# mLSTM and attention block, then two modulated convolution, attention and feed-forward layers

A Trainium2 kernel in raw Bass, and a series of changes to it. Each change is traced through the code, then its result is given.

SP streams the weights through a ring of three `raw` slots, ACT rounds each chunk into `hi`, and DVE or Pool subtracts to get `lo`; PE then multiplies high and low parts in three products per tile into PSUM groups that alternate between two bank pairs. `hi_done`, `lo_done_v`, `lo_done_p` and `mm_done` count chunks and order the ring, while `group_free0` and `group_free1` hand the PSUM groups back. Separate banks with `bank{i}_full` and `bank{i}_free` carry rotary rotations, attention scores, head outputs and column sums. In each of the two layers DVE runs convolution taps, rope, softmax, gating and residual updates, while ACT evaluates exponentials, tanh and SiLU and makes high parts. Modulation vectors for the layers are accumulated piece by piece in `ada_piece`, summed by PE through bank 2 and stored in `modT` by `ada_columns`.

## The inputs

The reference program's inputs, by name, type and shape:

~~~text
x: float32 [1, 256, 1024]
positions: int32 [1, 256]
g_mix_pre: float32 [1, 1024]
w_in: float32 [1, 1024, 3080]
b_igate: float32 [1, 4]
b_fgate: float32 [1, 4]
g_mlstm_out: float32 [1, 512]
w_out: float32 [1, 1024, 1024]
g_mix_post: float32 [1, 1024]
g_mlp_pre: float32 [1, 1024]
w_up: float32 [1, 1024, 4096]
w_down: float32 [1, 4096, 1024]
g_mlp_post: float32 [1, 1024]
c_2: float32 [1, 1024]
positions_2: int32 [1, 256]
ada_w_2: float32 [2, 1024, 6144]
ada_b_2: float32 [2, 6144]
norm1_g_2: float32 [2, 1024]
w_in_2: float32 [2, 1024, 4608]
lambda_q1_2: float32 [2, 64]
lambda_k1_2: float32 [2, 64]
lambda_q2_2: float32 [2, 64]
lambda_k2_2: float32 [2, 64]
subln_g_2: float32 [2, 128]
w_attn_o_2: float32 [2, 512, 1024]
dw_conv_w_2: float32 [2, 31, 1, 512]
dw_conv_b_2: float32 [2, 512]
conv_ln_g_2: float32 [2, 512]
conv_ln_b_2: float32 [2, 512]
w_conv_o_2: float32 [2, 512, 1024]
w_out_2: float32 [2, 1024, 1024]
norm2_g_2: float32 [2, 1024]
w_ffn_in_2: float32 [2, 1024, 5632]
w_ffn_out_2: float32 [2, 2816, 1024]
final_g_2: float32 [1024]
~~~

## The kernel

This version passes the check below. Parts that the changes do not touch are left out, as marked.

~~~python
from contextlib import ExitStack
import numpy as np
import concourse.bass as bass
from concourse import mybir
F32 = mybir.dt.float32
F32R = mybir.dt.float32r
I32 = mybir.dt.int32
ALU = mybir.AluOpType
ACT = mybir.ActivationFunctionType
AX = mybir.AxisListType
P = 128
S = 256
TT = S // P
D = 1024
KD = D // P
GF = 512
GT = GF // P
CK = 4
RING = 3
LEAD = 2
EPS = 1e-6
EPS_SUB = 1e-5
QK = 64
SCALE = QK ** -0.5
ATTN_HEADS = 4
FAR = 3e38
TAPS_BEFORE, ROPE_AT, TAPS_AFTER = (11, 11, 9, 7, 9, 7), ("", "", "q", "", "k", ""), (0, 0, 2, 3, 2, 3)
TAPS_PER_UNIT = 10
CONV_END = 5
UNITS = 8
TAPS = 31
MH = 4
LAYERS = 2
MODS = 48
ADA_GROUPS = MODS // GT
ADA_K = 2
ADA_RING = 4
ADA_P = KD // ADA_K
LAMBDA_INIT = [0.8 - 0.6 * float(np.exp(-0.3 * l)) for l in range(LAYERS)]
MAGIC = 1.5 * 2.0 ** 23
TWO_PI = (6.28125, 0.0019350051879882812, 3.0199157663446332e-07)
PI = float(np.float32(np.pi))
BEFORE_PI = 3.1415925
C_ID, C_ROT, C_ONE = 0, P, 2 * P
C_ADD, C_MUL, C_FREQ = 3 * P, 6 * P, 9 * P
C_ALL = 9 * P + 1
# ... lines 47 to 70 left out
    def __init__(self):
        self.n = {}
    def __call__(self, name, by=1):
        self.n[name] = self.n.get(name, 0) + by
        return self.n[name]
    def seen(self, name):
        return self.n.get(name, 0)
class Own:
    def __init__(self, eng, sem, steps):
        self.eng, self.sem, self.steps, self.n, self.last = eng, sem, steps, Tally(), None
    def __call__(self, ins, name=None, value=None):
# ... lines 82 to 84 left out
        return self.last[1]
    def settle(self):
        self.eng.wait_ge(self.sem(self.last[0]), self.last[1])
def plan(t):
    chunks, groups = [], {}
    def group(name, w, cols, tiles, start=0):
        _, ids = groups.setdefault(name, (len(groups), []))
        for k in range(start, tiles, CK):
# ... lines 93 to 110 left out
    for l in range(LAYERS):
# ... lines 112 to 120 left out
        for n in range(11):
            group((l, "ffn", n), t["w_ffn_in_2"][l], [(n * 256, 256), (2816 + n * 256, 256)], KD)
        for n in range(2):
            group((l, "down", n), t["w_ffn_out_2"][l], [(n * GF, GF)], 22)
    return chunks, groups
def two_blocks(nc, t, consts, out):
    chunks, groups = plan(t)
    NCH = len(chunks)
    first = {name: ids[0] for name, (_, ids) in groups.items()}
    pieces = LAYERS * ADA_GROUPS * ADA_P
    windows = [(range(groups[("out", 0)][1][1], first[(0, "in", 3)]),
                lambda c: 1.0 if c < first[("up", 0)] else 1.1 if c < first[("down", 0)] else 1.75),
               (range(first[(0, "attn", 0)], first[(1, "in", 3)]),
                lambda c: 0.5 if c < first[(0, "ffn", 0)] else 1.05 if c < first[(0, "down", 0)] else 1.75)]
    ada_pos, ada_at = [], {}
    for l, (window, share) in enumerate(windows):
        until = np.cumsum([share(c) for c in window[:-2]])
        for j in range(ADA_GROUPS * ADA_P):
            ada_pos.append(window[int(np.searchsorted(until, (j + 0.5) / (ADA_GROUPS * ADA_P) * until[-1]))])
            if j % ADA_P == ADA_P - 1:
                ada_at[ada_pos[-1] + 1] = (l, j // ADA_P)
    by_pool = set()
    for l in range(LAYERS):
        by_pool |= set(range(first[(l, "in", 1)], first[(l, "conv", 0)], 2))
    by_pool |= set(range(first[(0, "attn", 0)], first[(0, "down", 0)], 4))
    low_done, made = [], {"lo_done_v": 0, "lo_done_p": 0}
    for c in range(NCH):
        name = "lo_done_p" if c in by_pool else "lo_done_v"
        made[name] += 1
        low_done.append((name, made[name]))
    pack, srcs = {}, [
        ("g_mix_pre", t["g_mix_pre"][0], KD), ("g_mlstm", t["g_mlstm_out"][0], MH), ("g_mix_post", t["g_mix_post"][0], KD),
# ... lines 153 to 157 left out
    NROW = 0
# ... lines 159 to 161 left out
    NMOD = LAYERS * MODS
# ... lines 163 to 166 left out
    with ExitStack() as ctx:
        def sb(name, shape, dt=F32, on=ctx):
            return on.enter_context(nc.sbuf_tensor(name, shape, dt))
        def ps(name, shape):
            return ctx.enter_context(nc.psum_tensor(name, shape, F32))
        sems = {}
        def sem(name):
            if name not in sems:
                sems[name] = nc.alloc_semaphore(name)
            return sems[name]
# ... lines 177 to 187 left out
        act_lo = sb("act_lo", [P, KD, S], F32R)
        hf = sb("hf", [P, 4, S])
        sq = sb("sq", [P, KD, S])
        rstd = sb("rstd", [P, 2, S])
        tabs = sb("tabs", [P, 2, 2 * S])
        parT = sb("parT", [P, NROW])
        adabT = sb("adabT", [P, NMOD])
        modT = sb("modT", [P, NMOD])
        convw = sb("convw", [P, LAYERS * GT, TAPS])
        ca = sb("ca", [P, 2, KD])
        cols = sb("cols", [P, 40])
        small = sb("small", [P, 24])
        nlam = sb("nlam", [P, LAYERS])
        mixA = ExitStack()
        qk1 = sb("qk1", [P, KD, S], on=mixA)
        v1 = sb("v1", [P, TT, GF], on=mixA)
        early = ExitStack()
# ... lines 205 to 259 left out
        ones = cst[:, C_ONE:C_ONE + P]
        def pcols(name):
            at, _, tiles = pack[name]
            return parT[:, at:at + tiles]
        def banks(name):
            g = groups[name][0]
            return mm[:, 2 * (g % 2):2 * (g % 2) + 2, :]
        def tile_of(src, f):
            return src[:, f // 2, (f % 2) * S:(f % 2) * S + S]
        def freed(name):
            g = groups[name][0]
            return f"group_free{g % 2}", g // 2 + 1
        fill_at = {0: 0, 2: 1}
        ahead_of_norm = [("out", 1), ("down", 1)] + [(l, stage, 1) for l in range(LAYERS) for stage in ("out", "down")]
        todoA = [(("in", 2), 1)] + [(("in", g), j) for g in (3, 4, 5) for j in range(2)]
        def todoB(l):
            return [((l, "in", g), j) for g in (5, 6, 7, 8) for j in range(2)]
        def out_chunks(l):
            return sorted(groups[(l, "out", 0)][1] + groups[(l, "out", 1)][1])
        block = ctx.enter_context(nc.Block())
        @block.sync
        def _(sp):
# ... lines 282 to 290 left out
            for c, (nk, parts) in enumerate(chunks):
                while j < pieces and ada_pos[j] + 3 == c:
# ... lines 293 to 295 left out
                    src = t["ada_w_2"][i // ADA_GROUPS, k * P:(k + ADA_K) * P, i % ADA_GROUPS * GF:(i % ADA_GROUPS + 1) * GF]
                    sp.dma_start(ada_raw[:, j % ADA_RING], src.rearrange("(k p) f -> p k f", p=P)).then_inc(sem(f"ada_loaded{j % ADA_RING}"), 16)
                    j += 1
                if c >= RING:
                    name, value = low_done[c - RING]
                    sp.wait_ge(sem(name), value)
                for at, w, src in parts:
                    sp.dma_start(raw[:, c % RING, 0:nk, at:at + w], src).then_inc(sem(f"raw_loaded{c % RING}"), 16)
            for i in range(4):
                sp.wait_ge(sem("out_ready"), i + 1)
# ... lines 306 to 310 left out
        def _(pe):
# ... lines 312 to 318 left out
            def full(ins, i):
                ins.then_inc(sem(f"bank{i}_full"), 1)
            def wait(name, by=1):
                pe.wait_ge(sem(name), n(name, by))
            def tile_products(b0, slot, kk, k, tiles, a_hi, a_lo, ends):
# ... lines 324 to 330 left out
                return ins
            def chunk(name, j, a_hi, a_lo, token_major=False, ready=None, per=1):
                g, ids = groups[name]
                c = ids[j]
                nk = chunks[c][0]
                if j == 0 and g >= 2:
                    pe.wait_ge(sem(f"group_free{g % 2}"), g // 2)
                pe.wait_ge(sem(low_done[c][0]), low_done[c][1])
                w_hi, w_lo = hi[:, c % RING], lo[:, c % RING]
                b0 = 2 * (g % 2)
                for kk in range(nk):
                    k = CK * j + kk
                    if ready and k % per == 0:
                        wait(ready)
                    ends = j == len(ids) - 1 and kk == nk - 1
                    if token_major:
                        for tt in range(TT):
                            tok = slice(tt * P, tt * P + P)
                            for i, (a, w) in enumerate(((a_hi, w_hi), (a_lo, w_hi), (a_hi, w_lo))):
                                ins = pe.matmul(mm[:, b0 + tt, :], a[:, k, tok], w[:, kk, :], start=(k == 0 and i == 0),
                                                stop=(ends and i == 2), skip_group_check=True)
                    elif not (name in ahead_of_norm and j == len(ids) - 1):
                        ins = tile_products(b0, c % RING, kk, k, range(GT), a_hi, a_lo, ends)
                if name in ahead_of_norm and j == len(ids) - 1:
                    for pair in range(2):
                        for kk in range(nk):
                            ins = tile_products(b0, c % RING, kk, CK * j + kk, (2 * pair, 2 * pair + 1), a_hi, a_lo, kk == nk - 1)
                        if pair == 0:
                            ins.then_inc(sem("half_done"), 1)
                ins.then_inc(sem("mm_done"), 1)
                if c in ada_at:
                    l, q = ada_at[c]
                    i = l * ADA_GROUPS + q
                    pe.wait_ge(sem("ada_used"), (i + 1) * ADA_P)
                    full(pe.matmul(bank(2)[:], ones, ada_acc[:, i % 2, :], start=True, stop=True), 2)
            def product(name, a_hi, a_lo, **kw):
                for j in range(len(groups[name][1])):
                    chunk(name, j, a_hi, a_lo, **kw)
            def sum_squares():
                bank("a")
                for pair in range(KD // 2):
                    wait("sq_ready")
                    for k in (2 * pair, 2 * pair + 1):
                        ins = pe.matmul(pa[:, 0:S], ones, sq[:, k, :], start=(k == 0), stop=(k == KD - 1))
                full(ins, "a")
            def rope(qk, names="qk"):
                for name in names:
                    for j in range(2):
                        i = 2 * j
                        k = (0 if name == "q" else 4) + 2 * j
                        full(pe.matmul(bank(i)[:], rot, qk[:, k:k + 2, :], start=True, stop=True), i)
            def scores(qk, u):
                b = bank(0)
                r = slice(QK * (u % 2), QK * (u % 2) + QK)
                q, k = qk[r, u // 2, :], qk[r, 4 + u // 2, :]
                pe.matmul(b[:, 0:P], q[:, 0:P], k[:, 0:P], start=True, stop=True)
                full(pe.matmul(b[:, P:3 * P], q[:, P:S], k, start=True, stop=True), 0)
# ... lines 388 to 417 left out
            sum_squares()
            pe.wait_ge(sem("params_loaded"), 16 * (2 + len(srcs[::2])))
            pe.wait_ge(sem("more_params_loaded"), 16 * len(srcs[1::2]))
            b = bank(0)
            pe.transpose(b[:, 0:NROW], rows[0:NROW, :], ident[0:NROW, 0:NROW])
# ... lines 423 to 430 left out
            chunk(("in", 1), 0, act_hi, act_lo)
            pe.wait_ge(sem(freed(("in", 0))[0]), freed(("in", 0))[1])
            rope(qk1, "q")
            chunk(("in", 1), 1, act_hi, act_lo)
# ... lines 435 to 440 left out
            full(ins, 2)
            pe.wait_ge(sem(freed(("in", 1))[0]), freed(("in", 1))[1])
            rope(qk1, "k")
            chunk(("in", 2), 0, act_hi, act_lo, token_major=True)
# ... lines 445 to 448 left out
            for i in range(UNITS + 1):
# ... lines 450 to 457 left out
                if u == 0:
                    pe.wait_ge(sem(freed(("in", 2))[0]), freed(("in", 2))[1])
                if u >= 0:
                    apply_v(ptA[:, u % 2, :], v1, u * QK, QK, QK * (u % 2), u % 2 == 1)
# ... lines 462 to 466 left out
            for g in (3, 4):
                pe.wait_ge(sem(freed(("in", g))[0]), freed(("in", g))[1])
            def m_scores(h):
                full(pe.matmul(bank(1)[:], ident[0:4, h:h + 1].to_broadcast([4, P]), gate[:, 2:4, :], start=True, stop=True), 1)
# ... lines 471 to 498 left out
            for g in range(8):
                product(("up", g), act_hi, act_lo, ready="act_ready" if g == 0 else None)
            product(("down", 0), u_hi, u_lo, ready="u_ready", per=4)
            product(("down", 1), u_hi, u_lo)
            for _ in range(2):
                sum_squares()
            for l in range(LAYERS):
                product((l, "in", 3), act_hi, act_lo, ready="act_ready")
                for g in (4, 0):
                    product((l, "in", g), act_hi, act_lo)
                chunk((l, "in", 1), 0, act_hi, act_lo)
                pe.wait_ge(sem(freed((l, "in", 0))[0]), freed((l, "in", 0))[1])
                rope(qk2, "q")
                chunk((l, "in", 1), 1, act_hi, act_lo)
                chunk((l, "in", 2), 0, act_hi, act_lo, token_major=True)
                pe.wait_ge(sem(freed((l, "in", 1))[0]), freed((l, "in", 1))[1])
                rope(qk2, "k")
                chunk((l, "in", 2), 1, act_hi, act_lo, token_major=True)
                wait("rope_done", 4)
                scores(qk2, 0)
                for i in range(UNITS + 2):
                    if i == CONV_END + 2:
                        wait("csq_ready")
                        b = bank("a")
                        for k in range(GT):
                            ins = pe.matmul(b[:, 0:S], ones, csq[:, k, :], start=(k == 0), stop=(k == GT - 1))
                        full(ins, "a")
                    if i < UNITS:
# ... lines 527 to 537 left out
                    if i % 2 == 0 and i >= 2:
                        if i == 2:
                            pe.wait_ge(sem(freed((l, "in", 2))[0]), freed((l, "in", 2))[1])
                        apply_v(ptB, v2, (i // 2 - 1) * P, P, 0, True)
                    if i % 2 == 1 and i < UNITS:
# ... lines 543 to 565 left out
        def _(act):
            a = Own(act, sem, "act_step")
            n = Tally()
            def wait(name, by=1):
                act.wait_ge(sem(name), n(name, by))
            def full(i):
                wait(f"bank{i}_full")
                return pa if i == "a" else pv[i]
            def split(c):
                if c >= NCH:
                    return
                act.wait_ge(sem(f"raw_loaded{c % RING}"), landed[c])
                if c >= RING:
                    act.wait_ge(sem("mm_done"), c - RING + 1)
                nk = chunks[c][0]
                a(act.activation(hi[:, c % RING, 0:nk, :], raw[:, c % RING, 0:nk, :], ACT.Copy), "hi_done")
            def steps(name):
                for c in groups[name][1]:
                    split(c + LEAD)
            def complete(name):
                act.wait_ge(sem("mm_done"), groups[name][1][-1] + 1)
                return banks(name)
            def evacuate(name, dst, func=ACT.Copy, scale=1.0):
                a(act.activation(dst, complete(name), func, scale=scale), *freed(name))
            loaded = [None]
            def log_tables():
                if loaded[0] != "log":
                    act.preload_act_table_set("natural_log_exp_and_others")
                loaded[0] = "log"
            def other(func):
                loaded[0] = None
                return func
# ... lines 598 to 603 left out
            def squares_of_x(ready="x_ready"):
                log_tables()
                for pair in range(KD // 2):
                    wait(ready)
                    k = slice(2 * pair, 2 * pair + 2)
                    a(act.activation(sq[:, k, :], x[:, k, :], ACT.Square), "sq_ready")
            def high_of_norm(src, shift=None):
                for k in range(KD):
                    wait("hf_ready")
                    bias = shift[:, k:k + 1] if shift is not None else 0.0
                    a(act.activation(act_hi[:, k, :], src(k), ACT.Identity, bias=bias), "act_hi_ready")
            def high(src, dst, ready, done, scale=1.0):
                wait(ready)
                a(act.activation(dst, src, ACT.Copy, scale=scale), done)
# ... lines 618 to 623 left out
            def take_turned(pt):
                a(act.activation(pt, full(1)[:, 0:3 * P], ACT.Copy), "bank1_free")
# ... lines 626 to 724 left out
            for l in range(LAYERS):
# ... lines 726 to 738 left out
                for i in range(UNITS + 2):
# ... lines 740 to 746 left out
                    if i == CONV_END + 1:
                        wait("centred")
                        a(act.activation(csq[:, :, :], cacc[:, :, :], ACT.Square), "csq_ready")
                    if i % 2 == 0 and i >= 2:
                        wait("o_f32_ready")
                        a(act.activation(sq[:, 0, :], oB[:], ACT.Square), "hsq_ready")
                    if i == CONV_END + 2:
                        rstd_from(GF, 1, 1)
                        for k in range(GT + 1):
                            if k < GT:
                                wait("ln_ready")
                                silu_at = a(act.activation(csq[:, k, :], cacc[:, k, :], other(ACT.Silu), bias=pcols(("lnb", l))[:, k:k + 1]), "uc_f32_ready")
                            if k:
                                act.wait_ge(sem("uc_f32_ready"), silu_at - (k < GT))
                                a(act.activation(uc_hi[:, k - 1, :], csq[:, k - 1, :], ACT.Copy), "uc_hi_ready")
                    if i % 2 == 1 and i < UNITS:
                        take_turned(ptB[:])
                    if i % 2 == 1 and i >= 3:
                        h = (i - 3) // 2
                        rstd_from(P, 1, h % 2)
                    if i < UNITS and j == 1:
                        g = name[2] - 5
                        evacuate(name, gates[:, 4 * g:4 * g + 4, :], other(ACT.Tanh), 0.5)
                        log_tables()
                    if i % 2 == 1 and i >= 3:
                        high(hf[:, h % 2, :], o_hi[:, h, :], "on_ready", "o_hi_ready")
                for half in range(2):
                    steps((l, "attn", half))
                    for pair in (2 * half, 2 * half + 1):
                        k = slice(2 * pair, 2 * pair + 2)
                        high(gates[:, k, :], act_hi[:, k, :], "mixed_ready", "mixed_hi_ready", scale=0.5)
                for c in out_chunks(l):
                    split(c + LEAD)
                squares_of_x()
                rstd_from(D, 0, 0)
                high_of_norm(lambda k: hf[:, k % 4, :], shift=modT[:, l * MODS + 3 * KD:l * MODS + 4 * KD])
                for g in range(11):
                    steps((l, "ffn", g))
                    a(act.activation(sq[:, 0:2, :], complete((l, "ffn", g))[:, 0, :], other(ACT.Silu)), "silu_gate_ready")
                    high(sq[:, 4:6, :], u_hi[:, 2 * g:2 * g + 2, :], "u_f32_ready", "u_hi_ready")
                for half in range(2):
                    steps((l, "down", half))
            squares_of_x()
            rstd_from(D, 0, 1)
        @block.gpsimd
        def _(pool):
            p = Own(pool, sem, "pool_step")
            def split(c):
                if c not in by_pool:
                    return
                pool.wait_ge(sem("hi_done"), c + 1)
                nk = chunks[c][0]
                p(pool.tensor_tensor(lo[:, c % RING, 0:nk, :], raw[:, c % RING, 0:nk, :], hi[:, c % RING, 0:nk, :].bitcast(F32),
                                     ALU.subtract), "lo_done_p")
# ... lines 801 to 812 left out
        def _(dve):
            v = Own(dve, sem, "dve_step")
            n = Tally()
            def wait(name, by=1):
                dve.wait_ge(sem(name), n(name, by))
            def full(i):
                wait(f"bank{i}_full")
                return pv[i]
            def link(ins, name=None, value=None):
                v(ins, name, value)
                v.settle()
            def split(c):
                if c >= NCH or c in by_pool:
                    return
                dve.wait_ge(sem("hi_done"), c + 1)
                nk = chunks[c][0]
                v(dve.tensor_tensor(lo[:, c % RING, 0:nk, :], raw[:, c % RING, 0:nk, :], hi[:, c % RING, 0:nk, :].bitcast(F32),
                                    ALU.subtract), "lo_done_v")
            def ada_columns(c):
                if c not in ada_at:
                    return
                l, q = ada_at[c]
                b = full(2)
                m = hf[:, 0:2, :].rearrange("p a (b c) -> p (a b) c", b=2)
                link(dve.tensor_tensor(m, b[:].rearrange("p (f j) -> p f j", f=GT), ident.unsqueeze(1).to_broadcast([P, GT, P]), ALU.mult), "bank2_free")
                link(dve.tensor_reduce(small[:, 10:14], m, AX.X, ALU.add))
                mc = slice(l * MODS + q * GT, l * MODS + q * GT + GT)
                link(dve.tensor_tensor(modT[:, mc], small[:, 10:14], adabT[:, mc], ALU.add))
            def ada_piece(j):
# ... lines 842 to 844 left out
                for kk in range(ADA_K):
# ... lines 846 to 850 left out
                    else:
                        link(dve.scalar_tensor_tensor(out=acc, in0=w, scalar=ca[:, 1, k:k + 1], in1=acc, op0=ALU.mult, op1=ALU.add), name)
            def advance(c):
                split(c + LEAD)
                ada_columns(c - 1)
                for j in range(pieces):
                    if ada_pos[j] == c:
                        ada_piece(j)
            def steps(name):
                for c in groups[name][1]:
                    advance(c)
            def complete(name):
                dve.wait_ge(sem("mm_done"), groups[name][1][-1] + 1)
                return banks(name)
            def low(src, d_hi, d_lo, hi_done, done, scale=None, shift=None):
                wait(hi_done)
                h = d_hi.bitcast(F32)
                if scale is not None:
                    ins = dve.scalar_tensor_tensor(out=d_lo, in0=src, scalar=scale, in1=h, op0=ALU.mult, op1=ALU.subtract)
                elif shift is not None:
                    ins = dve.scalar_tensor_tensor(out=d_lo, in0=src, scalar=shift, in1=h, op0=ALU.add, op1=ALU.subtract)
                else:
                    ins = dve.tensor_tensor(d_lo, src, h, ALU.subtract)
                v(ins, done)
            def normalise(gain, slot, dst, shift=None):
                wait("rstd_ready")
                def low_part(k):
                    low(dst(k), act_hi[:, k, :], act_lo[:, k, :], "act_hi_ready", "act_ready",
                        shift=shift[:, k:k + 1] if shift is not None else None)
                for k in range(KD):
                    if k >= 4:
                        v.settle()
                    v(dve.scalar_tensor_tensor(out=dst(k), in0=x[:, k, :], scalar=gain[:, k:k + 1], in1=rstd[:, slot, :],
                                               op0=ALU.mult, op1=ALU.mult), "hf_ready")
                    if k >= 2:
                        low_part(k - 2)
                low_part(KD - 2)
                low_part(KD - 1)
                v.settle()
# ... lines 890 to 901 left out
            def softmax_max(u, s):
                b = full(0)
                i = u % 2
                for q, (lo_, hi_) in enumerate(((0, P), (P, 3 * P))):
                    v(dve.tensor_tensor_reduce(out=s[:, i, lo_:hi_], in0=b[:, lo_:hi_], in1=cst[:, C_ADD + lo_:C_ADD + hi_], scale=-SCALE,
                                               scalar=FAR, op0=ALU.add, op1=ALU.min, accum_out=small[:, 2 + 2 * i + q:3 + 2 * i + q]),
                      "bank0_free" if q else None)
                v.settle()
                dve.sem_inc(sem("max_ready"), 1)
            def rope(qk, blk, names="qk"):
                for j in [j for j in range(4) if "qqkk"[j] in names]:
                    i = 2 * (j % 2)
                    b = full(i)
                    z = hf[:, 0:2, :]
                    k = slice(2 * j, 2 * j + 2)
                    sn = tabs[:, blk, 0:S].unsqueeze(1).to_broadcast([P, 2, S])
                    cs = tabs[:, blk, S:2 * S].unsqueeze(1).to_broadcast([P, 2, S])
                    v(dve.tensor_tensor(z, b[:].rearrange("p (a s) -> p a s", a=2), sn, ALU.mult), f"bank{i}_free")
                    link(dve.tensor_tensor(qk[:, k, :], qk[:, k, :], cs, ALU.mult))
                    link(dve.tensor_tensor(qk[:, k, :], qk[:, k, :], z, ALU.add), "rope_done")
            def reduce_angles(i, ang):
                tmp, r = hf[:, 0, :], hf[:, 1, :]
                link(dve.tensor_scalar(tmp, ang, 1.0 / (2.0 * np.pi), MAGIC, ALU.mult, ALU.add))
                link(dve.tensor_scalar(tmp, tmp, MAGIC, None, ALU.subtract))
                link(dve.scalar_tensor_tensor(out=r, in0=tmp, scalar=-TWO_PI[0], in1=ang, op0=ALU.mult, op1=ALU.add))
                link(dve.scalar_tensor_tensor(out=r, in0=tmp, scalar=-TWO_PI[1], in1=r, op0=ALU.mult, op1=ALU.add))
                link(dve.scalar_tensor_tensor(out=r, in0=tmp, scalar=-TWO_PI[2], in1=r, op0=ALU.mult, op1=ALU.add))
                link(dve.tensor_scalar(tabs[:, i, 0:S], r, BEFORE_PI, -BEFORE_PI, ALU.min, ALU.max))
                link(dve.scalar_tensor_tensor(out=r, in0=tabs[:, i, 0:S], scalar=-1.0, in1=tabs[:, i, 0:S], op0=ALU.mult, op1=ALU.max))
                link(dve.tensor_scalar(tabs[:, i, S:2 * S], r, -1.0, PI / 2, ALU.mult, ALU.add), "angles_ready" if i else None)
# ... lines 932 to 964 left out
            v(dve.tensor_scalar(lams[0:1, 9:10], lams[0:1, 9:10], -LAMBDA_INIT[1], None, ALU.add), "lam_ready")
            b = full(0)
            dve.wait_ge(sem("const_loaded"), 16)
            link(dve.tensor_scalar(hf[:, 2:4, :], b[:].rearrange("p (a s) -> p a s", a=2), cst[:, C_FREQ:C_FREQ + 1], None, ALU.mult), "bank0_free")
            reduce_angles(0, hf[:, 2, :])
            reduce_angles(1, hf[:, 3, :])
            split(groups[("in", 1)][1][0] + LEAD)
            wait("tables_ready")
            rope(qk1, 0, "q")
            split(groups[("in", 1)][1][1] + LEAD)
            b = full(2)
            wait("gate_weights_loaded", 48)
            v(dve.tensor_scalar(gate[:, 0, :], b[0:4, 0:S], gbias[:, 0:1], None, ALU.add))
            v(dve.tensor_scalar(gate[:, 1, :], b[0:4, S:2 * S], gbias[:, 1:2], None, ALU.add), "bank2_free")
            v.settle()
            dve.sem_inc(sem("gates_biased"), 1)
            link(dve.memset(gate[:, 7, :], 0.0))
            rope(qk1, 0, "k")
            split(groups[("in", 2)][1][0] + LEAD)
            link(dve.tensor_copy(nlam[:], full(2)[:, 0:LAYERS]), "bank2_free")
            def gate_rows():
                wait("softplus_ready")
                link(dve.scalar_tensor_tensor(out=gate[:, 3, :], in0=gate[:, 1, :], scalar=0.0, in1=gate[:, 2, :], op0=ALU.min, op1=ALU.subtract))
                link(dve.tensor_tensor_scan(gate[:, 4, :], gate[:, 3, :], gate[:, 7, :], 0.0, ALU.add, ALU.add))
                link(dve.tensor_tensor(gate[:, 5, :], gate[:, 0, :], gate[:, 4, :], ALU.subtract))
                link(dve.tensor_tensor_scan(gate[:, 6, :], gate[:, 5, :], gate[:, 5, :], 0.0, ALU.max, ALU.max))
                link(dve.tensor_scalar(gate[:, 2, :], gate[:, 6, :], -1.0, None, ALU.mult))
                link(dve.tensor_tensor(gate[:, 3, :], gate[:, 2, :], gate[:, 4, :], ALU.subtract), "gate_rows_ready")
            def probs(u, p):
                i = u % 2
                wait("exp_done", 2)
                r = small[:, 14 + 2 * i:16 + 2 * i]
                link(dve.reciprocal(r, small[:, 6 + 2 * i:8 + 2 * i]))
                v(dve.tensor_scalar(p[:, i, 0:P], p[:, i, 0:P], r[:, 0:1], None, ALU.mult))
                v(dve.tensor_scalar(p[:, i, P:3 * P], p[:, i, P:3 * P], r[:, 1:2], None, ALU.mult), "probs_ready")
            def low_of_heads(h):
                low(hf[:, h % 2, :], att_hi[:, h, :], att_lo[:, h, :], "act_hi_ready", "act_ready")
                v.settle()
            softmax_max(0, sA)
            gate_rows()
            for i in range(UNITS + 1):
                if i < UNITS:
                    probs(i, pA)
                if i < len(todoA) - 1:
                    name, j = todoA[i]
                    split(groups[name][1][j] + LEAD)
                if i + 1 < UNITS:
                    softmax_max(i + 1, sA)
                if i % 2 == 1 and i >= 3:
                    low_of_heads(i // 2 - 1)
                if i >= 2 and i % 2 == 0:
                    h = i // 2 - 1
                    v(dve.tensor_copy(hf[:, h % 2, :], full(2)[:, 0:S]), "bank2_free")
                    v.settle()
                    dve.sem_inc(sem("of_ready"), 1)
                if i == len(todoA) - 1:
                    name, j = todoA[i]
                    split(groups[name][1][j] + LEAD)
            low_of_heads(UNITS // 2 - 1)
            link(dve.tensor_copy(acol[:].rearrange("p t h -> p (t h)"), full(0)[:, 0:8]), "bank0_free")
            def m_args(h):
                dve.wait_ge(sem("bank1_free"), UNITS + h + 1)
                i = h % 2
                v(dve.tensor_scalar(sA[:, i, 0:S], bcA[:, i, 0:S], acol[:, 0, h:h + 1], 0.0, ALU.add, ALU.min))
                v(dve.tensor_scalar(sA[:, i, S:3 * P], bcA[:, i, P:S], acol[:, 1, h:h + 1], 0.0, ALU.add, ALU.min), "mexp_arg_ready")
# ... lines 1030 to 1044 left out
                dve.sem_inc(sem("hm_ready"), 1)
            def m_final(h):
                i = h % 2
                wait("rstd_ready")
                link(dve.scalar_tensor_tensor(out=hf[:, 2 + i, :], in0=hmA[:, i, :], scalar=cols[:, 32 + h:33 + h], in1=rstd[:, i, :],
                                              op0=ALU.mult, op1=ALU.mult))
                dve.wait_ge(sem(freed(("in", 5))[0]), freed(("in", 5))[1])
                v(dve.scalar_tensor_tensor(out=hf[:, i, :], in0=mo[:, h, :], scalar=1.0, in1=hf[:, 2 + i, :], op0=ALU.add, op1=ALU.mult), "of_ready", MH + h + 1)
                low(hf[:, i, :], act_hi[:, 4 + h, :], act_lo[:, 4 + h, :], "act_hi_ready", "act_ready")
                v.settle()
            m_args(0)
            m_weights(0)
            for h in range(MH + 1):
                if h in fill_at:
                    split(groups[("out", fill_at[h])][1][0] + LEAD)
                if h + 1 < MH:
                    m_args(h + 1)
# ... lines 1062 to 1093 left out
            def update(name, half, gain):
                src = banks(name)
                for f in range(GT):
                    if half and f == 0:
                        wait("half_done")
                    elif f == (2 if half else 0):
                        complete(name)
                    k = GT * half + f
                    ins = dve.scalar_tensor_tensor(out=x[:, k, :], in0=tile_of(src, f), scalar=gain[:, k:k + 1], in1=x[:, k, :],
                                                   op0=ALU.mult, op1=ALU.add)
                    v(ins, *(freed(name) if f == GT - 1 else ()))
                    if f % 2:
                        v.settle()
                        dve.sem_inc(sem("x_ready"), 1)
            for l in range(LAYERS):
                mod = [modT[:, l * MODS + i * KD:l * MODS + (i + 1) * KD] for i in range(6)]
                gain1, gate1, gain2, gate2 = (cols[:, 8 * i:8 * i + 8] for i in range(4))
                v(dve.scalar_tensor_tensor(out=gain1, in0=mod[1], scalar=1.0, in1=pcols(("norm1", l)), op0=ALU.add, op1=ALU.mult))
                v(dve.tensor_scalar(gate1, mod[2], 1.0, None, ALU.add))
                v(dve.scalar_tensor_tensor(out=gain2, in0=mod[4], scalar=1.0, in1=pcols(("norm2", l)), op0=ALU.add, op1=ALU.mult))
                link(dve.tensor_scalar(gate2, mod[5], 1.0, None, ALU.add))
                normalise(gain1, 1, lambda k: hf[:, k % 4, :], shift=mod[0])
                steps((l, "in", 3))
                steps((l, "in", 4))
                link(dve.memset(cu[:, :, 0:TAPS - 1], 0.0))
                name, value = freed((l, "in", 4))
                dve.wait_ge(sem(name), value)
                u = cu[:, :, TAPS - 1:]
                link(dve.scalar_tensor_tensor(out=u, in0=csq[:], scalar=1.0, in1=u, op0=ALU.add, op1=ALU.mult))
                conv = conv_work(l)
                def taps(count):
                    for _ in range(count):
                        next(conv, None)
                for c, before, name, after in zip(sum((groups[(l, "in", g)][1] for g in range(3)), []), TAPS_BEFORE, ROPE_AT, TAPS_AFTER):
                    split(c + LEAD)
                    taps(before)
                    if name:
                        rope(qk2, 1, name)
                    taps(after)
                softmax_max(0, sB)
                def low_of_head(h):
                    low(hf[:, h % 2, :], o_hi[:, h, :], o_lo[:, h, :], "o_hi_ready", "o_ready")
                    v.settle()
                def gate_branch(branch, half):
                    at = (8 if branch == "conv" else 0) + 4 * half
                    g = gates[:, at:at + 4, :]
                    link(dve.scalar_tensor_tensor(out=g, in0=g, scalar=1.0, in1=complete((l, branch, half)).rearrange("p b (a s) -> p (b a) s", a=2),
                                                  op0=ALU.add, op1=ALU.mult), *freed((l, branch, half)))
                for i in range(UNITS + 2):
                    if i < UNITS:
# ... lines 1144 to 1147 left out
                        if c:
                            link(dve.tensor_scalar(r, r, nlam[:, l:l + 1], None, ALU.mult))
                        for q, (lo_, hi_) in enumerate(((0, P), (P, 3 * P))):
                            pc = pB[:, c, lo_:hi_]
                            if c == 0:
                                v(dve.tensor_scalar(pc, pc, r[:, q:q + 1], None, ALU.mult))
                            else:
                                v(dve.scalar_tensor_tensor(out=pc, in0=pc, scalar=r[:, q:q + 1], in1=pB[:, 0, lo_:hi_], op0=ALU.mult, op1=ALU.add),
                                  "probs_ready" if q else None)
                        v.settle()
                        c = groups[todoB(l)[i][0]][1][todoB(l)[i][1]]
                    else:
                        c = groups[(l, "conv", i - UNITS)][1][0]
                        advance(c)
                    if i + 1 < UNITS:
                        softmax_max(i + 1, sB)
                    if i == CONV_END + 1:
                        link(dve.tensor_scalar(hf[:, 2, :], full(2)[:, 0:S], 1.0 / GF, None, ALU.mult), "bank2_free")
                        link(dve.tensor_tensor(cacc[:], cacc[:], hf[:, 2:3, :].to_broadcast([P, GT, S]), ALU.subtract), "centred")
                    if i % 2 == 0 and i >= 2:
                        if i >= 4:
                            low_of_head(i // 2 - 2)
                        link(dve.tensor_copy(oB[:], full(2)[:, 0:S]), "bank2_free")
                        dve.sem_inc(sem("o_f32_ready"), 1)
                    if i < UNITS - 1:
                        split(c + LEAD)
                    if i <= CONV_END:
                        taps(TAPS_PER_UNIT)
                    if i == CONV_END + 2:
                        wait("rstd_ready")
                        for k in range(GT):
                            v(dve.scalar_tensor_tensor(out=cacc[:, k, :], in0=cacc[:, k, :], scalar=pcols(("lng", l))[:, k:k + 1], in1=rstd[:, 1, :],
                                                       op0=ALU.mult, op1=ALU.mult), "ln_ready")
                        for k in range(GT):
                            low(csq[:, k, :], uc_hi[:, k, :], uc_lo[:, k, :], "uc_hi_ready", "uc_ready")
                        v.settle()
                    if i == UNITS - 1:
                        split(c + LEAD)
                    if i % 2 == 1 and i >= 3:
                        h = (i - 3) // 2
                        wait("rstd_ready")
                        v(dve.scalar_tensor_tensor(out=hf[:, h % 2, :], in0=oB[:], scalar=cols[:, 36 + l:37 + l], in1=rstd[:, h % 2, :],
                                                   op0=ALU.mult, op1=ALU.mult), "on_ready")
                    if i >= UNITS:
                        gate_branch("conv", i - UNITS)
                low_of_head(ATTN_HEADS - 1)
                for half in range(2):
                    steps((l, "attn", half))
                    gate_branch("attn", half)
                    pairs = [slice(2 * pair, 2 * pair + 2) for pair in (2 * half, 2 * half + 1)]
                    for k in pairs:
                        v(dve.tensor_tensor(gates[:, k, :], gates[:, k, :], gates[:, 8 + k.start:8 + k.stop, :], ALU.add), "mixed_ready")
                    for k in pairs:
                        low(gates[:, k, :], act_hi[:, k, :], act_lo[:, k, :], "mixed_hi_ready", "mixed_split", scale=0.5)
                for c in out_chunks(l):
                    advance(c)
                for half in range(2):
                    update((l, "out", half), half, gate1)
                normalise(gain2, 0, lambda k: hf[:, k % 4, :], shift=mod[3])
                for g in range(11):
                    steps((l, "ffn", g))
                    src = complete((l, "ffn", g))
                    wait("silu_gate_ready")
                    link(dve.tensor_tensor(sq[:, 4:6, :], sq[:, 0:2, :], src[:, 1, :].rearrange("p (a s) -> p a s", a=2), ALU.mult), *freed((l, "ffn", g)))
                    dve.sem_inc(sem("u_f32_ready"), 1)
                    k = slice(2 * g, 2 * g + 2)
                    low(sq[:, 4:6, :], u_hi[:, k, :], u_lo[:, k, :], "u_hi_ready", "u_ready")
                    v.settle()
                for half in range(2):
                    steps((l, "down", half))
                    update((l, "down", half), half, gate2)
            wait("rstd_ready")
            gain = pcols("final")
            for k in range(KD):
                v(dve.scalar_tensor_tensor(out=outf[:, k, :], in0=x[:, k, :], scalar=gain[:, k:k + 1], in1=rstd[:, 1, :],
# ... lines 1223 to 1227 left out
_INS = ["x", "positions", "g_mix_pre", "w_in", "b_igate", "b_fgate", "g_mlstm_out", "w_out", "g_mix_post", "g_mlp_pre",
# ... lines 1229 to 1232 left out
def kernel(**inputs):
# ... lines 1234 to 1239 left out
    for name in _INS:
        a = _np.ascontiguousarray(inputs[name])
        arrays[f"in_{name}_dram"] = a
        aps[name] = nc.dram_tensor(f"in_{name}_dram", a.shape, _mybir.dt.from_np(a.dtype), kind="ExternalInput").ap()
    c = constants()
    arrays["constants_dram"] = c
    consts = nc.dram_tensor("constants_dram", c.shape, _mybir.dt.float32, kind="ExternalInput").ap()
    out = nc.dram_tensor("out_0_dram", (1, S, D), _mybir.dt.float32, kind="ExternalOutput").ap()
# ... lines 1248 to 1251 left out
~~~

## The check

Each version is built for the chip and then run in the instruction-level simulator with its race detector on. The run must end, and the outputs must be finite and agree with the reference within bounds. A version can fail by a data race (a PSUM bank conflict among them), a semaphore race, a deadlock, NaN or inf, wrong values, a read of memory that it has not written, or a refusal by the build. The simulator fills memory that was never written with NaN and refuses most reads of bytes that still belong to an earlier tile.

## Change 1, to the kernel above

~~~diff
--- before.py
+++ after.py
@@ -504,15 +504,12 @@
                 sum_squares()
             for l in range(LAYERS):
                 product((l, "in", 3), act_hi, act_lo, ready="act_ready")
-                for g in (4, 0):
+                for g in (4, 0, 1):
                     product((l, "in", g), act_hi, act_lo)
-                chunk((l, "in", 1), 0, act_hi, act_lo)
-                pe.wait_ge(sem(freed((l, "in", 0))[0]), freed((l, "in", 0))[1])
-                rope(qk2, "q")
-                chunk((l, "in", 1), 1, act_hi, act_lo)
                 chunk((l, "in", 2), 0, act_hi, act_lo, token_major=True)
-                pe.wait_ge(sem(freed((l, "in", 1))[0]), freed((l, "in", 1))[1])
-                rope(qk2, "k")
+                for g in (0, 1):
+                    pe.wait_ge(sem(freed((l, "in", g))[0]), freed((l, "in", g))[1])
+                rope(qk2)
                 chunk((l, "in", 2), 1, act_hi, act_lo, token_major=True)
                 wait("rope_done", 4)
                 scores(qk2, 0)
~~~

In the two-layer stage, PE now finishes both chunks of `(l, "in", 1)` and the first chunk of `(l, "in", 2)` before issuing both rope rotations together. Two things are to be checked: whether the `low_done` count that PE awaits for that `(l, "in", 2)` chunk is reached without DVE first passing `rope(qk2, 1, "q")`, and whether `bank0_free` and `bank2_free` still order PE's rotations against DVE's reads.

Let b be the first chunk of `(l, "in", 1)`; the awaited `(l, "in", 2)` chunk is b+2, and `range(first[(l, "in", 1)], first[(l, "conv", 0)], 2)` puts it in `by_pool`. DVE's `split(b+2)` returns at once. Pool's waits for `hi_done` at b+3, ACT's `split` for its load and `mm_done` at b, and SP's load for `low_done[b-1]`, which DVE raises inside `steps((l, "in", 4))`. Chunk b+1 is DVE's, split at the second entry of the `zip`; "q" stands at the third. PE therefore gets both counts with DVE still short of the rope.

PE calls `bank` for 0, 2, 0, 2. No `ada_at` key lies in these chunks, so the moved `chunk` calls write only `mm`, and the sequence on each bank is unchanged. DVE reads 0, 2 for "q" and 0, 2 for "k", each product raising `bank{i}_free`. Between the two it needs `split(b+3)`, whose ACT side asks `mm_done` at b+1, already passed before the rotations. Reads and rotations alternate without a circle.

Verdict: it passes the check.

Result: the version passed the check.

## Change 2, on top of change 1

~~~diff
--- before.py
+++ after.py
@@ -24,7 +24,6 @@
 SCALE = QK ** -0.5
 ATTN_HEADS = 4
 FAR = 3e38
-TAPS_BEFORE, ROPE_AT, TAPS_AFTER = (11, 11, 9, 7, 9, 7), ("", "", "q", "", "k", ""), (0, 0, 2, 3, 2, 3)
 TAPS_PER_UNIT = 10
 CONV_END = 5
 UNITS = 8
@@ -142,7 +141,6 @@
     by_pool = set()
     for l in range(LAYERS):
         by_pool |= set(range(first[(l, "in", 1)], first[(l, "conv", 0)], 2))
-    by_pool |= set(range(first[(0, "attn", 0)], first[(0, "down", 0)], 4))
     low_done, made = [], {"lo_done_v": 0, "lo_done_p": 0}
     for c in range(NCH):
         name = "lo_done_p" if c in by_pool else "lo_done_v"
@@ -195,7 +193,7 @@
         modT = sb("modT", [P, NMOD])
         convw = sb("convw", [P, LAYERS * GT, TAPS])
         ca = sb("ca", [P, 2, KD])
-        cols = sb("cols", [P, 40])
+        cols = sb("cols", [P, 44])
         small = sb("small", [P, 24])
         nlam = sb("nlam", [P, LAYERS])
         mixA = ExitStack()
@@ -752,10 +750,9 @@
                         for k in range(GT + 1):
                             if k < GT:
                                 wait("ln_ready")
-                                silu_at = a(act.activation(csq[:, k, :], cacc[:, k, :], other(ACT.Silu), bias=pcols(("lnb", l))[:, k:k + 1]), "uc_f32_ready")
+                                a(act.activation(csq[:, k, :], cacc[:, k, :], other(ACT.Tanh), scale=0.5, bias=cols[:, 40 + k:41 + k]), "ln_tanh_ready")
                             if k:
-                                act.wait_ge(sem("uc_f32_ready"), silu_at - (k < GT))
-                                a(act.activation(uc_hi[:, k - 1, :], csq[:, k - 1, :], ACT.Copy), "uc_hi_ready")
+                                high(csq[:, k - 1, :], uc_hi[:, k - 1, :], "uc_f32_ready", "uc_hi_ready", scale=0.5)
                     if i % 2 == 1 and i < UNITS:
                         take_turned(ptB[:])
                     if i % 2 == 1 and i >= 3:
@@ -779,7 +776,7 @@
                 high_of_norm(lambda k: hf[:, k % 4, :], shift=modT[:, l * MODS + 3 * KD:l * MODS + 4 * KD])
                 for g in range(11):
                     steps((l, "ffn", g))
-                    a(act.activation(sq[:, 0:2, :], complete((l, "ffn", g))[:, 0, :], other(ACT.Silu)), "silu_gate_ready")
+                    a(act.activation(sq[:, 0:2, :], complete((l, "ffn", g))[:, 0, :], other(ACT.Tanh), scale=0.5), "silu_gate_ready")
                     high(sq[:, 4:6, :], u_hi[:, 2 * g:2 * g + 2, :], "u_f32_ready", "u_hi_ready")
                 for half in range(2):
                     steps((l, "down", half))
@@ -1109,6 +1106,7 @@
                 v(dve.tensor_scalar(gate1, mod[2], 1.0, None, ALU.add))
                 v(dve.scalar_tensor_tensor(out=gain2, in0=mod[4], scalar=1.0, in1=pcols(("norm2", l)), op0=ALU.add, op1=ALU.mult))
                 link(dve.tensor_scalar(gate2, mod[5], 1.0, None, ALU.add))
+                link(dve.tensor_scalar(cols[:, 40:44], pcols(("lnb", l)), 0.5, None, ALU.mult))
                 normalise(gain1, 1, lambda k: hf[:, k % 4, :], shift=mod[0])
                 steps((l, "in", 3))
                 steps((l, "in", 4))
@@ -1121,12 +1119,15 @@
                 def taps(count):
                     for _ in range(count):
                         next(conv, None)
-                for c, before, name, after in zip(sum((groups[(l, "in", g)][1] for g in range(3)), []), TAPS_BEFORE, ROPE_AT, TAPS_AFTER):
+                for c in groups[(l, "in", 0)][1] + groups[(l, "in", 1)][1]:
                     split(c + LEAD)
-                    taps(before)
-                    if name:
-                        rope(qk2, 1, name)
-                    taps(after)
+                    taps(13)
+                first_v, second_v = groups[(l, "in", 2)][1]
+                split(first_v + LEAD)
+                taps(6)
+                rope(qk2, 1)
+                split(second_v + LEAD)
+                taps(10)
                 softmax_max(0, sB)
                 def low_of_head(h):
                     low(hf[:, h % 2, :], o_hi[:, h, :], o_lo[:, h, :], "o_hi_ready", "o_ready")
@@ -1175,8 +1176,14 @@
                         for k in range(GT):
                             v(dve.scalar_tensor_tensor(out=cacc[:, k, :], in0=cacc[:, k, :], scalar=pcols(("lng", l))[:, k:k + 1], in1=rstd[:, 1, :],
                                                        op0=ALU.mult, op1=ALU.mult), "ln_ready")
-                        for k in range(GT):
-                            low(csq[:, k, :], uc_hi[:, k, :], uc_lo[:, k, :], "uc_hi_ready", "uc_ready")
+                        for k in range(GT + 1):
+                            if k < GT:
+                                wait("ln_tanh_ready")
+                                link(dve.tensor_scalar(cacc[:, k, :], cacc[:, k, :], pcols(("lnb", l))[:, k:k + 1], None, ALU.add))
+                                v(dve.scalar_tensor_tensor(out=csq[:, k, :], in0=csq[:, k, :], scalar=1.0, in1=cacc[:, k, :], op0=ALU.add, op1=ALU.mult),
+                                  "uc_f32_ready")
+                            if k:
+                                low(csq[:, k - 1, :], uc_hi[:, k - 1, :], uc_lo[:, k - 1, :], "uc_hi_ready", "uc_ready", scale=0.5)
                         v.settle()
                     if i == UNITS - 1:
                         split(c + LEAD)
@@ -1205,7 +1212,10 @@
                     steps((l, "ffn", g))
                     src = complete((l, "ffn", g))
                     wait("silu_gate_ready")
-                    link(dve.tensor_tensor(sq[:, 4:6, :], sq[:, 0:2, :], src[:, 1, :].rearrange("p (a s) -> p a s", a=2), ALU.mult), *freed((l, "ffn", g)))
+                    link(dve.scalar_tensor_tensor(out=sq[:, 2:4, :], in0=sq[:, 0:2, :], scalar=1.0, in1=src[:, 0, :].rearrange("p (a s) -> p a s", a=2),
+                                                  op0=ALU.add, op1=ALU.mult))
+                    link(dve.scalar_tensor_tensor(out=sq[:, 4:6, :], in0=sq[:, 2:4, :], scalar=0.5, in1=src[:, 1, :].rearrange("p (a s) -> p a s", a=2),
+                                                  op0=ALU.mult, op1=ALU.mult), *freed((l, "ffn", g)))
                     dve.sem_inc(sem("u_f32_ready"), 1)
                     k = slice(2 * g, 2 * g + 2)
                     low(sq[:, 4:6, :], u_hi[:, k, :], u_lo[:, k, :], "u_hi_ready", "u_ready")
~~~

The change computes both SiLUs as tanh on ACT plus DVE arithmetic, keeps halved `lnb` in `cols[:, 40:44]`, regroups taps around one `rope(qk2, 1)`, and trims `by_pool`. Two things are to be checked: whether `ln_tanh_ready` and `uc_f32_ready` order every access to `csq` and `cacc`, and whether DVE completes every split PE needs before `rope(qk2, 1)` waits for its banks.

ACT's Tanh reads `cacc[:, k, :]` after `ln_ready`, writes `csq[:, k, :]` and raises `ln_tanh_ready`. Only then does DVE add `lnb` to that `cacc` tile, form (csq + 1)·cacc and raise `uc_f32_ready`; ACT's `high` follows, then DVE's `low` after `uc_hi_ready`. ACT issues Tanh k before `high` k-1, and DVE issues product k before `low` k-1, so neither waits in a circle. The bias `cols[:, 40:44]` is linked before `normalise`, ahead of `ln_ready`. Both formulas equal z·sigmoid(z), and in the ffn loop `freed` sits on the last read of `src`.

With b the first chunk of `(l, "in", 1)`, PE needs b, b+1 and b+2 before its rotations. Pool makes b and b+2; DVE's four loop entries make b+1 and b+3. `split(b+3)` needs ACT's `mm_done` at b+1, reached when PE finishes chunk b. `split(b+4)` returns, and `rope(qk2, 1)` meets banks 0, 2, 0, 2. Taps total 68 + 60 = 128 against 124. `low_done` is rebuilt from the trimmed `by_pool`.

Verdict: it passes the check.

Result: the version passed the check.

## Change 3, on top of change 2

~~~diff
--- before.py
+++ after.py
@@ -502,12 +502,15 @@
                 sum_squares()
             for l in range(LAYERS):
                 product((l, "in", 3), act_hi, act_lo, ready="act_ready")
-                for g in (4, 0, 1):
+                for g in (4, 0):
                     product((l, "in", g), act_hi, act_lo)
+                chunk((l, "in", 1), 0, act_hi, act_lo)
+                pe.wait_ge(sem(freed((l, "in", 0))[0]), freed((l, "in", 0))[1])
+                rope(qk2, "q")
+                chunk((l, "in", 1), 1, act_hi, act_lo)
                 chunk((l, "in", 2), 0, act_hi, act_lo, token_major=True)
-                for g in (0, 1):
-                    pe.wait_ge(sem(freed((l, "in", g))[0]), freed((l, "in", g))[1])
-                rope(qk2)
+                pe.wait_ge(sem(freed((l, "in", 1))[0]), freed((l, "in", 1))[1])
+                rope(qk2, "k")
                 chunk((l, "in", 2), 1, act_hi, act_lo, token_major=True)
                 wait("rope_done", 4)
                 scores(qk2, 0)
~~~

PE's `rope(qk2, "q")` moves back between the two chunks of `(l, "in", 1)` and `rope(qk2, "k")` between those of `(l, "in", 2)`, while DVE keeps its single `rope(qk2, 1)`. Two things are to be checked: whether PE's four rotations meet DVE's four in matching order on banks 0 and 2, and whether DVE's splits before that call depend on no PE work behind `bank0_free`.

PE's `rope(qk2, "q")` rotates tiles 0:2 into bank 0 and 2:4 into bank 2; `rope(qk2, "k")` rotates 4:6 and 6:8 into the same banks. DVE's single call walks j = 0 to 3 with `i = 2 * (j % 2)`, so it reads banks 0, 2, 0, 2 and rewrites `qk[:, 2 * j:2 * j + 2, :]`, the same tiles in the same order. Each DVE product waits `bank{i}_full`, so the rotation has read its tiles before they change, and the waits on `freed` for groups 0 and 1 precede "q" and "k". PE's second use of bank 0 follows DVE's first `bank0_free`.

Let b be the first chunk of `(l, "in", 1)`. Before that call DVE itself splits b+1 and b+3; b, b+2 and b+4 belong to Pool. `split(b+1)` needs ACT's `mm_done` at b-1 and `split(b+3)` at b+1, which PE reaches with chunk b, ahead of "q". SP's wait before it loads b+3 is for Pool's `low_done[b]`. If PE stands at "k" for `bank0_free`, DVE's whole path to `rope(qk2, 1)` is already served.

Verdict: it passes the check.

Result: the version passed the check.

## Change 4, on top of change 2

~~~diff
--- before.py
+++ after.py
@@ -776,7 +776,7 @@
                 high_of_norm(lambda k: hf[:, k % 4, :], shift=modT[:, l * MODS + 3 * KD:l * MODS + 4 * KD])
                 for g in range(11):
                     steps((l, "ffn", g))
-                    a(act.activation(sq[:, 0:2, :], complete((l, "ffn", g))[:, 0, :], other(ACT.Tanh), scale=0.5), "silu_gate_ready")
+                    a(act.activation(sq[:, 0:2, :], complete((l, "ffn", g))[:, 0, :], other(ACT.Silu)), "silu_gate_ready")
                     high(sq[:, 4:6, :], u_hi[:, 2 * g:2 * g + 2, :], "u_f32_ready", "u_hi_ready")
                 for half in range(2):
                     steps((l, "down", half))
~~~

In the ffn loop, ACT now applies Silu to the gate half instead of Tanh with scale 0.5, writing to `sq[:, 0:2, :]` as before. Two things are to be checked: whether `other(ACT.Silu)` leaves the `loaded` table state right for later log-set functions, and whether the value in `sq[:, 0:2, :]` is the one that DVE's two `scalar_tensor_tensor` steps assume.

`other(func)` sets `loaded[0] = None` and returns the function, whichever it is. The next `log_tables()` then finds that `loaded[0]` is not "log" and calls `preload_act_table_set("natural_log_exp_and_others")`; `squares_of_x` begins with that call. The table state is treated as it was for Tanh.

DVE's two steps are unchanged: `sq[:, 2:4, :]` becomes (sq[:, 0:2, :] + 1)·g with g from `src[:, 0, :]`, and `sq[:, 4:6, :]` becomes half of that times `src[:, 1, :]`. With t = tanh(g/2) the factor 0.5·g·(1 + t) is g·sigmoid(g). ACT now stores s = g·sigmoid(g) itself, so the factor is 0.5·g·(1 + s). At g = 2, s is 1.76 and the factor 2.76 instead of 1.76; at g = -2, s is -0.24 and the factor -0.76 instead of -0.24.

`silu_gate_ready` and `u_f32_ready` keep their counts, so the run ends. Every one of the 11 ffn groups in both layers sends the wrong product into `u_hi` and `u_lo`, through the down product and into `x`, and the output is wrong.

Verdict: it gives wrong values.

Result: the version gave wrong values.

~~~text
output 0 (1, 256, 1024): relative error 8.367e-01 (under 2e-2 is asked for); farthest at (0, 167, 47): -63.16619110107422 for 75.81702423095703
~~~

## Change 5, on top of change 2

~~~diff
--- before.py
+++ after.py
@@ -141,6 +141,7 @@
     by_pool = set()
     for l in range(LAYERS):
         by_pool |= set(range(first[(l, "in", 1)], first[(l, "conv", 0)], 2))
+    by_pool |= set(range(first[(0, "attn", 0)], first[(0, "down", 0)], 4))
     low_done, made = [], {"lo_done_v": 0, "lo_done_p": 0}
     for c in range(NCH):
         name = "lo_done_p" if c in by_pool else "lo_done_v"
~~~

The change adds every fourth chunk from `(0, "attn", 0)` up to `(0, "down", 0)` to `by_pool`, so Pool instead of DVE computes the `lo` part of those chunks. Two things are to be checked: whether the `low_done` counts match the order in which Pool and DVE raise `lo_done_p` and `lo_done_v`, and whether Pool's writes to `lo` follow PE's last reads of that ring slot.

The loop over `range(NCH)` picks "lo_done_p" for a chunk in `by_pool` and "lo_done_v" otherwise, and stores the running count in `low_done`. DVE's `split` returns for members of `by_pool`, and Pool's returns for all others, so each chunk raises exactly one of the two. Moving a chunk to Pool lowers all later "lo_done_v" targets by one and raises the "lo_done_p" targets by one; PE's wait on `low_done[c]` and SP's on `low_done[c - RING]` read the same table.

Pool writes `lo[:, c % RING]` after `hi_done` reaches c+1. ACT raises that count after `mm_done` reaches c - RING + 1 = c-2, so PE has counted chunks 0 to c-3, and c-3 is the slot's previous user. `mm_done` sits on the chunk's last matmul, and the Trainium skill's page on TensorE states that matmuls complete in program order, so all reads of the slot are over. Pool's inputs stay intact too: SP reloads `raw` for c+3 only after `low_done[c]`, and ACT rewrites `hi` for c+3 only after PE has counted chunk c.

Verdict: it passes the check.

Result: the version passed the check.
